# A change to a kernel

A Trainium2 kernel in Tile. Each change is traced through the code before it is run; then its result is given, and at the end why.

## The inputs

From the reference program:

~~~python
D_MODEL = 1024
BATCH = 1
SEQ = 2048
DEPTH = 2
GRID_W = 64
CTX_LEN = 256
N_EVEN = (DEPTH + 1) // 2
N_ODD = DEPTH // 2
NORM_EPS = 1e-6
SSD_WIDTH = D_MODEL
SSD_HEAD_DIM = 64
SSD_HEADS = SSD_WIDTH // SSD_HEAD_DIM
SSD_GROUPS = 4
SSD_STATE = 128
SSD_CONV = 5
SSD_CHUNK = 128
CONV_CH = SSD_WIDTH + 2 * SSD_GROUPS * SSD_STATE
S5_WIDTH = D_MODEL // 2
S5_GROUP = 16
S5_GROUPS = S5_WIDTH // S5_GROUP
S5_STATE = 64
DT_MIN = 1e-3
DT_MAX = 1e-1
EVEN_CUTS = [SSD_WIDTH, SSD_WIDTH + CONV_CH, SSD_WIDTH + CONV_CH + 2 * SSD_HEADS,
             SSD_WIDTH + CONV_CH + 2 * SSD_HEADS + S5_WIDTH]
EVEN_IN = EVEN_CUTS[-1] + S5_WIDTH
EVEN_OUT = SSD_WIDTH + S5_WIDTH
ATTN_HEAD_DIM = 64
ATTN_Q_HEADS = D_MODEL // ATTN_HEAD_DIM
ATTN_KV_HEADS = 4
ATTN_Q_BLOCK = 128
Q_W = ATTN_Q_HEADS * ATTN_HEAD_DIM
KV_W = ATTN_KV_HEADS * ATTN_HEAD_DIM
ODD_CUTS = [Q_W, Q_W + KV_W, Q_W + 2 * KV_W]
ODD_IN = 2 * Q_W + 2 * KV_W
ROPE_PAIRS = ATTN_HEAD_DIM // 4
ROPE_THETA = 10000.0
~~~

The reference program's inputs, by name, type and shape:

~~~text
x: float32 [1, 2048, 1024]
c: float32 [1, 1024]
ctx: float32 [1, 256, 1024]
c_ctx: float32 [1024]
ada_w: float32 [2, 1024, 3072]
ada_b: float32 [2, 3072]
ev_w_in: float32 [1, 1024, 4128]
ev_conv_w: float32 [1, 2048, 5]
ev_conv_b: float32 [1, 2048]
ev_dt_bias: float32 [1, 2, 16]
ev_a_log: float32 [1, 2, 16]
ev_d_ssd: float32 [1, 16]
ev_ssd_norm: float32 [1, 1024]
ev_lam_re: float32 [1, 2, 32, 64]
ev_lam_im: float32 [1, 2, 32, 64]
ev_log_step: float32 [1, 2, 32]
ev_b_re: float32 [1, 32, 64, 16]
ev_b_im: float32 [1, 32, 64, 16]
ev_c_re: float32 [1, 2, 32, 16, 64]
ev_c_im: float32 [1, 2, 32, 16, 64]
ev_d_s5: float32 [1, 512]
ev_glu_w: float32 [1, 512, 512]
ev_glu_b: float32 [1, 512]
ev_w_out: float32 [1, 1536, 1024]
od_w_in: float32 [1, 1024, 2560]
od_q_gain: float32 [1, 64]
od_k_gain: float32 [1, 64]
od_w_out: float32 [1, 1024, 1024]
final_gain: float32 [1024]
~~~

## The kernel

This version passes the check below. Parts that the changes do not touch are left out, as marked.

~~~python
import math
from contextlib import ExitStack
import concourse.bass as bass
import concourse.tile as tile
from concourse import mybir
from concourse._compat import with_exitstack
from concourse.masks import make_identity
F32 = mybir.dt.float32
F32R = mybir.dt.float32r
F16 = mybir.dt.float16
BF16 = mybir.dt.bfloat16
AF = mybir.ActivationFunctionType
# ... lines 13 to 16 left out
P = 128
DM = 1024
KC = DM // P
T = 2304
# ... lines 21 to 25 left out
        self.ctx, self.tc, self.nc, self.I, self.S = ctx, tc, tc.nc, I, S
def sub_lo(eng, lo, full, hi):
    eng.tensor_tensor(out=lo, in0=full, in1=hi.bitcast(F32), op=ALU.subtract)
def mm3(nc, ps, ah, al, bh, bl, n, first=True, last=True):
    for k in range(n):
        nc.tensor.matmul(ps, ah(k), bh(k), start=first and k == 0, stop=False)
        nc.tensor.matmul(ps, ah(k), bl(k), start=False, stop=False)
        nc.tensor.matmul(ps, al(k), bh(k), start=False, stop=last and k == n - 1)
def rms_rstd(E, pool, x, width, tag, junk):
    nc = E.nc
    ss = pool.tile([P, 1], F32, tag=tag + "s", name=tag + "s")
    nc.scalar.activation(out=junk, in_=x, func=AF.Square, accum_out=ss)
    r = pool.tile([P, 1], F32, tag=tag + "r", name=tag + "r")
    nc.gpsimd.tensor_scalar(out=r, in0=ss, scalar1=1.0 / width, scalar2=EPS, op0=ALU.mult, op1=ALU.add)
    nc.gpsimd.tensor_tensor(out=r, in0=r, in1=E.mhalf, op=ALU.pow)
    return r
# ... lines 42 to 46 left out
def modulation(E, parts, width, pool, wps, bufs=2, psbufs=1, ahead=None, bank=None):
    nc, I, S = E.nc, E.I, E.S
    jobs = [dict(layer=l, c=c, col=col) for l, c0, c1, col in parts for c in range(c0, c1, width)]
    n = width // P
    def fetch(j):
        J = jobs[j]
        J["w"] = pool.tile([P, KC, width], F32, tag="adaw", name="adaw", bufs=bufs)
        b, o = divmod(J["c"], 512)
        for ks in (slice(0, KC // 2), slice(KC // 2, KC)):
# ... lines 56 to 63 left out
    def rows(J):
        J["m"] = pool.tile([2, width], F32, tag="modr", name="modr")
        nc.scalar.activation(out=J["m"], in_=J["ps"][0:2, :width], func=AF.Copy)
        c = J["c"] - 2 * DM
        if c >= 0:
            nc.sync.dma_start(out=S["gate"][J["layer"], :, c:c + width], in_=J["m"])
    def turn(J):
        if J["c"] < 2 * DM:
            J["pt"] = wps.tile([P, 4, 2], F32, tag="modt", name="modt", bufs=1)
            for k in range(n):
                nc.tensor.transpose(J["pt"][:, k, :], J["m"][:, k * P:(k + 1) * P], E.ident[0:2, 0:2])
    def store(J):
        if J["c"] < 2 * DM:
            a, k0 = divmod(J["c"] // P, KC)
            nc.vector.tensor_scalar(out=J["col"][:, a, k0:k0 + n], in0=J["pt"][:, :n], scalar1=float(a), scalar2=None,
# ... lines 79 to 89 left out
def late_modulation(E, pool, wps, bank):
    return modulation(E, [(0, 2 * DM, 3 * DM, None), (1, 0, 3 * DM, E.col1)], 256, pool, wps, bank=bank)
def even_projections(E, last):
    nc, I, S, tc = E.nc, E.I, E.S, E.tc
    v, gp = nc.vector, nc.gpsimd
    NT = T // P
    with ExitStack() as ctx:
# ... lines 97 to 103 left out
        tps = ctx.enter_context(tc.tile_pool(name="ev_tp", bufs=3, space=PSUM, reuse_waits="tile"))
# ... lines 105 to 112 left out
        def split(blk):
            wh = wpool.tile([P, KC, P], F32R, tag="wh", name="wh", bufs=4)
            wl = wpool.tile([P, KC, P], F32R, tag="wl", name="wl", bufs=4)
            for h, r in enumerate(raw.pop(blk)):
                ks = slice(h * KC // 2, (h + 1) * KC // 2)
                nc.scalar.activation(out=wh[:, ks], in_=r, func=AF.Copy)
# ... lines 119 to 131 left out
        def to_natural(pool, src, dst, t0, n, c0):
# ... lines 133 to 136 left out
            o = pool.tile([P, 512], F32, tag="nat", name="nat")
# ... lines 138 to 141 left out
        with tc.tile_pool(name="ev_st", bufs=2, reuse_waits="tile") as st:
            X = {}
            def load(ti, queue=nc.sync):
                x = st.tile([P, DM], F32, tag="x", name="x", bufs=3)
# ... lines 146 to 148 left out
            def norm(ti):
                x = X[ti]
                r = rms_rstd(E, st, x, DM, "nx", st.tile([P, 512], F32, tag="nat", name="junk").bitcast(BF16))
                v.tensor_scalar(out=x, in0=x, scalar1=r, scalar2=None, op0=ALU.mult)
            def transposed(ti, q):
                i, t = where[ti]
                s = 1 if i == 0 else 0
                tk = slice(t * P, (t + 1) * P)
                x = X[ti]
                ks = slice(4 * q, 4 * q + 4)
                pt = tps.tile([P, 512], F32, tag="tp", name="tp")
                for k in range(4):
                    nc.tensor.transpose(pt[:, k * P:(k + 1) * P], x[:, (4 * q + k) * P:(4 * q + k + 1) * P], E.ident)
                a = st.tile([P, 4, P], F32, tag="a", name="a")
                for k in range(4):
                    kk = 4 * q + k
                    nc.scalar.activation(out=a[:, k], in_=pt[:, k * P:(k + 1) * P], func=AF.Identity,
# ... lines 166 to 178 left out
            def prepare(n):
                nonlocal ready
                for _ in range(n):
                    if ready < 2 * NT:
                        ti, q = divmod(ready, 2)
# ... lines 184 to 190 left out
            for i, (t0, n) in enumerate(TB):
                for blk in range(4):
# ... lines 193 to 200 left out
                    o = st.tile([P, 512], F32, tag="act", name="act")
                    nc.scalar.activation(out=o[:, :n], in_=ps[:, :n], func=AF.Copy)
                    nc.sync.dma_start(out=S["uT"][blk * P:(blk + 1) * P, t0:t0 + n], in_=o[:, :n])
                    later.append(lambda o=o, t0=t0, n=n, blk=blk: to_natural(st, o, S["un"], t0, n, blk * P))
# ... lines 205 to 211 left out
        def halo(r, n, prev):
            if prev is None:
# ... lines 214 to 234 left out
        def time_step_weights():
# ... lines 236 to 238 left out
            nc.scalar.activation(out=w[0], in_=dr, func=AF.Copy)
# ... lines 240 to 242 left out
        for cb in range(16):
            w = W.pop(cb + 4)
            prev = None
            for i, (t0, n) in enumerate(TB):
# ... lines 247 to 255 left out
                nc.scalar.activation(out=r[:, 2:2 + n], in_=ps[:, :n], func=AF.Copy)
# ... lines 257 to 263 left out
        for i in (2, 1, 0, 4, 3):
# ... lines 265 to 267 left out
            o = cpool.tile([P, 512], F32, tag="act", name="act", bufs=4) if i != 3 else last
# ... lines 269 to 271 left out
    return lambda: nc.sync.dma_start(out=S["dtT"][:, TB[3][0]:TB[3][0] + TB[3][1]], in_=last[0:32])
NCH = T // P
BORDER = [1, 0] + list(range(NCH - 1, 1, -1))
def ssd_prepare(E, sp, bank):
    nc, I, S = E.nc, E.I, E.S
# ... lines 277 to 336 left out
    v.tensor_tensor(out=fl(q), in0=fl(x), in1=fl(lnd), op=ALU.subtract)
# ... lines 338 to 340 left out
    for d in range(2):
# ... lines 342 to 345 left out
        pt = bank()[:, :W1]
        nc.tensor.matmul(pt, ones[:, 2], f1(la), start=True, stop=True)
        yield
        v.tensor_tensor(out=f1(q), in0=pt, in1=f1(x), op=ALU.subtract)
        nc.scalar.activation(out=f1(e), in_=pt, func=AF.Exp)
# ... lines 351 to 353 left out
    v.tensor_tensor(out=fl(lnd), in0=fl(lnd), in1=fl(x), op=ALU.subtract)
# ... lines 355 to 374 left out
    def tile(self, i, shape, dt, name):
        return self.pool.tile(shape, dt, tag=f"g{i}", name=name)
# ... lines 377 to 385 left out
def gate_weights(nc, slots, engines, dst, src, c0):
# ... lines 387 to 394 left out
    for k in range(0, n, 2):
        hi, lo = [w[k // 2] for w in dst]
        fetch(k + 2)
        raw = raws.pop(0)
        nc.scalar.activation(out=hi, in_=raw, func=AF.Copy)
        sub_lo(engines[k // 2 % len(engines)], lo, raw, hi)
# ... lines 401 to 403 left out
def ssd(E, keep, slots):
    nc, I, S, tc = E.nc, E.I, E.S, E.tc
    v, gp = nc.vector, nc.gpsimd
    NBK = 256
    hv = lambda t: t.rearrange("p (h q) -> p h q", q=64)
    with ExitStack() as outer:
# ... lines 410 to 423 left out
        def split_chunk(a, c):
            nc.scalar.activation(out=AH[:, c % 2], in_=a, func=AF.Copy)
# ... lines 426 to 437 left out
        def load_decays(h, pool):
            c, j = divmod(h, 2)
# ... lines 440 to 447 left out
        def mask(h, d):
            c, j = divmod(h, 2)
# ... lines 450 to 453 left out
        def decays(h, d, i0=0, i1=8):
            c, j = divmod(h, 2)
# ... lines 456 to 458 left out
        def both(h):
            c, j = divmod(h, 2)
# ... lines 461 to 467 left out
        def decay(d, c, sin):
            s = xq.tile([P, 1024], F32, tag="s", name="s")
            if sin is not None:
# ... lines 471 to 473 left out
        def state(psum, b, xw, s, first, j):
            ps = psum.tile([P, 512], F32, tag="st", name="st")
# ... lines 476 to 479 left out
            sl = slice(j * 512, (j + 1) * 512)
            if first:
# ... lines 482 to 484 left out
        with ExitStack() as ctx:
            wp = ctx.enter_context(tc.tile_pool(name="sg_w", bufs=1, reuse_waits="tile"))
            sp = ctx.enter_context(tc.tile_pool(name="sg_s", bufs=1, reuse_waits="tile"))
# ... lines 488 to 490 left out
            tps = ctx.enter_context(tc.tile_pool(name="sg_t", bufs=2, space=PSUM, reuse_waits="tile"))
            sps = ctx.enter_context(tc.tile_pool(name="sg_p", bufs=2, space=PSUM, reuse_waits="tile"))
# ... lines 493 to 499 left out
            def load_s5(n):
                tb = slice(n * NBK, (n + 1) * NBK)
# ... lines 502 to 512 left out
            NB_ = T // NBK
            ORDER = list(reversed(range(NB_)))
# ... lines 515 to 525 left out
            def gate_unit(n, o, gT):
                ps = mps.tile([P, 512], F32, tag="mm", name="mm")
                os_ = slice(o * P, (o + 1) * P)
# ... lines 529 to 533 left out
            def activate(n):
# ... lines 535 to 539 left out
                for q in range(2):
                    pt = tps.tile([P, 512], F32, tag="tp", name="tp")
                    for k in range(2):
                        for t in range(2):
                            nc.tensor.transpose(pt[:, (2 * k + t) * P:(2 * k + t + 1) * P],
                                                YT[n][t][:, (2 * q + k) * P:(2 * q + k + 1) * P], E.ident)
                    for k in range(2):
                        kk = 2 * q + k
                        v.scalar_tensor_tensor(out=uT[:, kk], in0=uT[:, kk], scalar=cols[:, kk:kk + 1],
                                               in1=pt[:, k * NBK:(k + 1) * NBK], op0=ALU.mult, op1=ALU.add)
                    ks = slice(2 * q, 2 * q + 2)
# ... lines 551 to 561 left out
                for x, t, r, ks in ge:
                    v.scalar_tensor_tensor(out=x, in0=t, scalar=1.0, in1=x, op0=ALU.add, op1=ALU.mult)
                    nc.scalar.activation(out=yh[:, ks], in_=uT[:, ks], func=AF.Copy)
                    sub_lo(v, yl[:, ks], uT[:, ks], yh[:, ks])
                    yield
            def glu_unit(n, o, gT, out_):
                yh, yl = GLU[n]
                ps = mps.tile([P, 512], F32, tag="mm", name="glu")
                os_ = slice(o * P, (o + 1) * P)
# ... lines 571 to 590 left out
            def sweep_step():
# ... lines 592 to 596 left out
                for j in range(2):
                    state(sps, b, xw, s, sb[0] is None, j)
# ... lines 599 to 631 left out
            for i, n in enumerate(ORDER):
                ahead = lambda j: ORDER[i + j] if i + j < NB_ else None
                gT = sp.tile([P, 4, NBK], F32, tag="gT", name="gT")
                act = activate(n)
                pre = ahead_steps() if i == NB_ - 1 else iter(())
                if i:
                    next(act)
                    if ahead(1) is not None:
                        load_s5(ahead(1))
                for o in range(4):
# ... lines 642 to 655 left out
                    if 2 < i < NB_ - 1 and o == 0:
# ... lines 657 to 660 left out
                if ahead(1) is not None:
                    split_block(ahead(1))
                if ahead(2) is not None:
# ... lines 664 to 677 left out
        with ExitStack() as ctx:
# ... lines 679 to 682 left out
            psum = ctx.enter_context(tc.tile_pool(name="so_p", bufs=2, space=PSUM, reuse_waits="tile"))
# ... lines 684 to 697 left out
            def norm(c):
                C[c]["r"] = rms_rstd(E, yz, C[c]["y"], DM, "yr", C[c]["z"])
# ... lines 700 to 708 left out
            def weights(h):
                c, j = divmod(h, 2)
# ... lines 711 to 734 left out
            def across(c, j, sf):
                D = C[c]
                for d, st in ((0, sf), (1, D["sb"])):
                    if st is None:
                        continue
                    po = psum.tile([P, 512], F32, tag="yo", name="yo")
                    for gg in range(2):
                        g = 2 * j + gg
                        nc.tensor.matmul(po[:, gg * 256:(gg + 1) * 256], D["cT"][:, g], st[:, g * 256:(g + 1) * 256],
# ... lines 744 to 768 left out
            for h in range(NH + 1):
                c, j = divmod(h, 2)
# ... lines 771 to 782 left out
                for u in {NH - 3: (h, h + 1), NH - 2: (h + 1,)}.get(h, (h,)):
                    if 2 < u < NH and h < NH - 1:
                        z_unit(*divmod(u, 2))
# ... lines 786 to 791 left out
                for t in TY.pop(h - 1, ()):
                    cc, jj = divmod(h - 1, 2)
# ... lines 794 to 808 left out
                if live:
                    pd = inner(c, j)
                    if c + 1 < NCH:
                        state(stp, C[c]["b"], C[c]["xw"], SF[c + 1], SF[c] is None, j)
# ... lines 813 to 828 left out
NK = T // 16
# ... lines 830 to 854 left out
def cmul(eng, outr, outi, ar, ai, br, bi, t0, t1):
# ... lines 856 to 860 left out
    tt(out=outr, in0=outr, in1=t0, op=ALU.subtract)
# ... lines 862 to 871 left out
def s5_parameters(E):
    nc, I, S, tc = E.nc, E.I, E.S, E.tc
    v = nc.vector
    with tc.tile_pool(name="s5p", bufs=1, reuse_waits="tile") as sp:
# ... lines 876 to 878 left out
        lr, li, st, ph, r, q = mk("lr"), mk("li"), mk("st"), mk("ph"), mk("r"), mk("q")
        nc.sync.dma_start(out=lr, in_=I["lam_re"])
        nc.sync.dma_start(out=li, in_=I["lam_im"])
        nc.sync.dma_start(out=st, in_=I["log_step"])
# ... lines 883 to 890 left out
        exp_accurate(nc, sp, st, st, [P, NG])
        v.tensor_tensor(out=ph, in0=li, in1=st, op=ALU.mult)
        v.tensor_tensor(out=st, in0=lr, in1=st, op=ALU.mult)
        exp_accurate(nc, sp, st, st, [P, NG])
# ... lines 895 to 902 left out
        sn, cs = mk("sn"), mk("cs")
        nc.scalar.activation(out=sn, in_=r, func=AF.Sin)
        nc.scalar.activation(out=cs, in_=r, func=AF.Sin, scale=0.5)
        v.tensor_tensor(out=cs, in0=cs, in1=cs, op=ALU.mult)
        v.tensor_scalar(out=cs, in0=cs, scalar1=-2.0, scalar2=1.0, op0=ALU.mult, op1=ALU.add)
        ar, ai = PWr[:, 1], PWi[:, 1]
        v.tensor_tensor(out=ar, in0=st, in1=cs, op=ALU.mult)
        v.tensor_tensor(out=ai, in0=st, in1=sn, op=ALU.mult)
# ... lines 911 to 922 left out
        v.tensor_tensor(out=f_i, in0=t0, in1=t1, op=ALU.subtract)
# ... lines 924 to 934 left out
        F, B = slice(0, 64), slice(64, P)
        for w, pb, pc in ((PWr, R["PBr"], R["PCr"]), (PWi, R["PBi"], R["PCi"])):
            v.tensor_copy(pb[F], w[F, 0:16][:, ::-1])
            v.tensor_copy(pb[B], w[B, 0:16])
            v.tensor_copy(pc[F], w[F, 0:17][:, ::-1])
# ... lines 940 to 947 left out
def s5(E, finish, slots):
    nc, I, S, tc = E.nc, E.I, E.S, E.tc
    NB = NG // 8
    F, B = slice(0, 64), slice(64, P)
    v, gp = nc.vector, nc.gpsimd
    with ExitStack() as ctx:
        pp = ctx.enter_context(tc.tile_pool(name="s5par", bufs=1, reuse_waits="tile"))
        RT = pp.tile([P, sum(w for _, w in S5R[2:])], F32, tag="RT", name="RT")
        R = s5_views(RT, S5R[2:])
        uT = pp.tile([P, NG, 2, NK], F32, tag="s5uT", name="s5uT")
        V = pp.tile([P, NK + 1, 2, NG], F32, tag="s5V", name="s5V")
        ctx.enter_context(tc.manual_schedule())
        def ctable(pr, pi, xr, xi, n, conj, o_r, o_i, tile_, engines):
# ... lines 961 to 969 left out
            er.tensor_tensor(out=o_r, in0=o_r, in1=t, op=ALU.add if conj else ALU.subtract)
# ... lines 971 to 973 left out
            ei.tensor_tensor(out=o_i, in0=o_i, in1=t2, op=ALU.subtract if conj else ALU.add)
        with tc.tile_pool(name="s5a", bufs=2, reuse_waits="tile") as sa, tc.tile_pool(name="s5b", bufs=3, space=PSUM, reuse_waits="tile") as bps:
            first = sum(w for _, w in S5R[:4])
            R0 = sa.tile([P, first], F32, tag="R0", name="R0", bufs=1)
            nc.sync.dma_start(out=R0, in_=S["s5r"][:, :first])
            R0 = s5_views(R0, S5R[:4])
            U, US, BM, UV = {}, {}, {}, {}
            def load_u(bt):
                if bt < NB:
                    c0 = P * bt
                    U[bt] = [sa.tile([n, 16, P], F32, tag="u" + c, name="u" + c) for c, n in (("l", P), ("c", KCTX))]
                    for t, rows in zip(U[bt], (slice(NCTX, None), slice(0, NCTX))):
                        nc.sync.dma_start(out=t, in_=S["un"][rows, c0:c0 + P].rearrange("(k s) c -> k s c", s=16))
            def by_group(bt):
                if bt < NB:
                    US[bt] = []
                    for c, t in zip("lc", U.pop(bt)):
                        w = sa.tile([t.shape[0], 8, 16, 16], F32, tag="us" + c, name="us" + c)
                        nc.scalar.activation(out=w, in_=t.rearrange("k s (g j) -> k g s j", j=16), func=AF.Copy)
                        US[bt].append(w.rearrange("k g s j -> k g (s j)"))
                        yield
            def tables_b(j, engines):
                if j < NG // 4:
                    sl = slice(4 * j, 4 * j + 4)
# ... lines 998 to 1000 left out
            def front_u(g):
                if g < NG:
                    us, gl = US[g // 8], g % 8
                    pu = bps.tile([P, 2, NK], F32, tag="pu", name="pu")
                    for sb in range(2):
                        bs = slice(sb * P, (sb + 1) * P)
                        nc.tensor.transpose(pu[:, sb, 0:KCTX], us[1][:, gl, bs], E.ident[:KCTX, :KCTX])
                        nc.tensor.transpose(pu[:, sb, KCTX:], us[0][:, gl, bs], E.ident)
                    v.tensor_copy(uT[:, g], pu)
            def front_b(g):
                if g < NG:
                    pb = bps.tile([P, 2, 2, P], F32, tag="pb", name="pb")
                    for ri, t in enumerate(BM[g // 4]):
                        for sb in range(2):
                            nc.tensor.transpose(pb[:, ri, sb], t[:, g % 4, sb * 8:sb * 8 + 8].rearrange("p s j -> p (s j)"), E.ident)
                    UV[g] = slots.tile(6 + g % 3, [P, 2, 2, P], F32, "bT")
                    nc.scalar.activation(out=UV[g], in_=pb, func=AF.Copy)
            def chunk_inputs(g):
                bT = UV.pop(g)
                pv = bps.tile([P, 2, NK], F32, tag="pv", name="pv", bufs=2)
                for ri in range(2):
                    for sb in range(2):
                        nc.tensor.matmul(pv[:, ri], bT[:, ri, sb], uT[:, g, sb], start=(sb == 0), stop=(sb == 1))
                vo = lambda a, lo, hi: V[a, lo:hi, :, g].rearrange("p k r -> p r k")
                nc.scalar.activation(out=vo(F, 1, NK + 1), in_=pv[F], func=AF.Copy)
                v.tensor_copy(vo(B, 1, KCTX + 1)[:, :, ::-1], pv[B, :, 0:KCTX])
                v.tensor_copy(vo(B, KCTX + 1, NK + 1)[:, :, ::-1], pv[B, :, KCTX:])
# ... lines 1028 to 1062 left out
        def load_tt(g, tt=None):
            if tt is None:
# ... lines 1065 to 1073 left out
        def own_chunk(g):
            py = ps.tile([P, 2, NK], F32, tag="pu", name="py")
# ... lines 1076 to 1078 left out
            nc.scalar.activation(out=uT[:, g], in_=py, func=AF.Copy)
        AHEAD = dict(zip(range(OWN0, NK - 1, 7), [*range(0, 20, 2), 17, *range(20, 28, 2)]))
        EARLY = set(AHEAD.values())
        with tc.tile_pool(name="s5s", bufs=2, reuse_waits="tile") as ss:
# ... lines 1083 to 1085 left out
            def inputs(q):
                for n, t in zip(("bbr", "bbi"), L48):
                    for a, o in ((F, 0), (B, 16), (slice(0, P), 32)):
                        nc.scalar.activation(out=t[a, :, o:o + 16], in_=R[n][a, 4 * q:4 * q + 4], func=AF.Copy)
            def tables(q):
                sl = slice(4 * q, 4 * q + 4)
# ... lines 1092 to 1094 left out
            def tables_mm(q):
                for g in (0, 2):
                    Q = ss.tile([48, 2, 272], F32, tag="Q", name="Q", bufs=2)
                    for gl in range(2):
                        pq = ps.tile([48, 272], F32, tag="pv", name="pq")
                        for ri in range(2):
                            nc.tensor.matmul(pq, L48[ri][:, g + gl], fl(CT[q][ri][:, g + gl], 0, 17), start=(ri == 0), stop=(ri == 1))
                        nc.scalar.activation(out=Q[:, gl], in_=pq, func=AF.Copy)
# ... lines 1103 to 1109 left out
            mods = late_modulation(E, ss, mps, lambda: ps.tile([P, 512], F32, tag="pb", name="modps"))
# ... lines 1111 to 1133 left out
        steps = ssd_prepare(E, ctx.enter_context(tc.tile_pool(name="ssd_p", bufs=1, reuse_waits="tile")),
                            lambda: ps.tile([P, 288], F32, tag="pv", name="prep"))
        def states(q):
            H = sy.tile([P, 2, 4, NK], F32, tag="H", name="H")
            hin = lambda a, lo, hi, ri: V[a, lo:hi, ri, 4 * q:4 * q + 4].rearrange("p k g -> p g k")
            HQ[q] = H
            for ri in range(2):
                nc.scalar.activation(out=H[F, ri], in_=hin(F, 0, NK, ri), func=AF.Copy)
# ... lines 1142 to 1144 left out
        def outputs(g):
            q, gl = divmod(g, 4)
            H = HQ[q]
            py = ps.tile([P, 2, NK], F32, tag="pu", name="py")
# ... lines 1149 to 1157 left out
            else:
                nc.scalar.activation(out=yT, in_=py, func=AF.Copy)
            return yT
        def back(g, yT):
            q, gl = divmod(g, 4)
# ... lines 1163 to 1165 left out
            po = ps.tile([P, 2, 2, P], F32, tag="pb", name="po")
# ... lines 1167 to 1169 left out
            cs = slice(gl * 16, gl * 16 + 16)
            v.tensor_copy(yl[:, :, cs][:, ::-1], po[:, 0].rearrange("p a (t i) -> p (a t) i", i=16))
            nc.scalar.activation(out=yc[:, :, cs][:, ::-1], in_=po[0:KCTX, 1].rearrange("p a (t i) -> p (a t) i", i=16), func=AF.Copy)
# ... lines 1173 to 1178 left out
        def gate_parts():
            hi, lo = E.w1
# ... lines 1181 to 1185 left out
            def split(k):
                for i, w in enumerate(E.w1):
                    w.append(slots.part(2 + 2 * k + i))
                nc.scalar.activation(out=hi[k], in_=raws[k], func=AF.Copy)
                sub_lo(gp, lo[k], raws[k], hi[k])
# ... lines 1191 to 1202 left out
        E.w1, E.a = ([], []), []
# ... lines 1204 to 1211 left out
        for g in range(NG):
# ... lines 1213 to 1228 left out
            if prev:
                back(*prev)
            prev = cur
        back(*prev)
        for _ in steps:
            pass
NQH, NKV, HD = 16, 4, 64
def split_raw(nc, eng, hi, lo, raw):
    nc.scalar.activation(out=hi, in_=raw, func=AF.Copy)
    sub_lo(eng, lo, raw, hi)
def even_output_odd_projections(E, finish, keep):
    nc, I, S, tc = E.nc, E.I, E.S, E.tc
    v, gp = nc.vector, nc.gpsimd
    NT = T // P
    with ExitStack() as ctx:
        tp = ctx.enter_context(tc.tile_pool(name="od_r", bufs=2, reuse_waits="tile"))
        sp = ctx.enter_context(tc.tile_pool(name="od_s", bufs=2, reuse_waits="tile"))
        mps = ctx.enter_context(tc.tile_pool(name="od_p", bufs=5, space=PSUM, reuse_waits="tile"))
        tps = ctx.enter_context(tc.tile_pool(name="od_t", bufs=3, space=PSUM, reuse_waits="tile"))
# ... lines 1248 to 1251 left out
        def load_e(i):
            Y[i] = sp.tile([P, DM], F32, tag="h", name="y")
# ... lines 1254 to 1259 left out
        def load_x(i):
            X[i] = xp.tile([P, DM], F32, tag="x", name="x")
            c0 = i * P - NCTX
            nc.sync.dma_start(out=X[i], in_=I["ctx"][i * P:(i + 1) * P, :] if c0 < 0 else I["x"][c0:c0 + P, :])
        def split_s5(i):
            ch, cl, o = AB[i][2:]
            nc.scalar.activation(out=ch, in_=o, func=AF.Copy)
            sub_lo(gp, cl, o, ch)
        def transpose_y(i, q):
# ... lines 1269 to 1271 left out
            pt = tps.tile([P, 512], F32, tag="tp", name="tp")
            for k in range(4):
                kk = 4 * q + k
                nc.tensor.transpose(pt[:, k * P:(k + 1) * P], Y[i][:, kk * P:(kk + 1) * P], E.ident)
            ks = slice(4 * q, 4 * q + 4)
            p4 = pt.rearrange("p (k t) -> p k t", t=P)
            nc.scalar.activation(out=AB[i][0][:, ks], in_=p4, func=AF.Copy)
# ... lines 1279 to 1298 left out
        def fetch_w(b, k, tag):
            if tag is None:
# ... lines 1301 to 1317 left out
        def split_e(j):
# ... lines 1319 to 1324 left out
            for i in range(2):
                g = cols[:, k + i:k + i + 1]
                nc.scalar.activation(out=eh[:, i], in_=raw[:, i], func=AF.Copy, scale=g)
                v.scalar_tensor_tensor(out=el[:, i], in0=raw[:, i], scalar=g, in1=eh[:, i].bitcast(F32),
                                       op0=ALU.mult, op1=ALU.subtract)
        def gains():
            for i, n in enumerate(("q_gain", "k_gain")):
# ... lines 1332 to 1334 left out
                sw = lambda a: a.rearrange("p (x y c) -> p x y c", x=2, y=2)
                gp.tensor_scalar(out=sw(gn[:, i, 1]), in0=sw(gn[:, i, 0])[:, :, ::-1], scalar1=1.0, scalar2=None, op0=ALU.mult)
# ... lines 1337 to 1342 left out
        def residual(i, c, po):
            cs = slice(c * 512, (c + 1) * 512)
            g = gate[1 if i * P < NCTX else 0]
            t = tp.tile([P, 512], F32, tag="t1", name="t", bufs=3)
            v.tensor_tensor(out=t, in0=po, in1=g[:, cs], op=ALU.mult)
            gp.tensor_tensor(out=X[i][:, cs], in0=X[i][:, cs], in1=t, op=ALU.add)
# ... lines 1349 to 1359 left out
        def rotate(ps, nh, tab, ss):
# ... lines 1361 to 1363 left out
            if tab is None:
# ... lines 1365 to 1374 left out
        def store_split(t1, nb, dh, dl, r0, c0, eng=nc.sync):
            pt = tps.tile([P, 512], F32, tag="tp", name="tp")
            for b in range(nb):
                nc.tensor.transpose(pt[:, b * P:(b + 1) * P], t1[:, b * P:(b + 1) * P], E.ident)
            w = nb * P
            hi = tp.tile([P, 512], F32R, tag="qh", name="qh", bufs=1)
            lo = tp.tile([P, 512], F32R, tag="ql", name="ql", bufs=1)
            nc.scalar.activation(out=hi[:, :w], in_=pt[:, :w], func=AF.Copy)
            sub_lo(v, lo[:, :w], pt[:, :w], hi[:, :w])
            def store():
                for d, t in ((dh, hi), (dl, lo)):
                    eng.dma_start(out=d[r0:r0 + w, c0:c0 + P].rearrange("(b p) t -> p b t", p=P),
                                  in_=t[:, :w].bitcast(F32).rearrange("p (b t) -> p b t", t=P))
            if eng is nc.sync:
# ... lines 1389 to 1392 left out
        def load(ti):
            x = sp.tile([P, DM], F32, tag="h", name="h")
            nc.sync.dma_start(out=x, in_=S["h"][ti * P:(ti + 1) * P, :])
            cs = None
            if ti * P >= NCTX:
                cs = tp.tile([P, 2, HD], F32, tag="cs", name="cs", bufs=1)
                nc.sync.dma_start(out=cs, in_=I["rope"][ti * P - NCTX:(ti + 1) * P - NCTX])
            XS[ti] = (x, cs)
        def prepare_norm(ti):
            x, cs = XS[ti]
# ... lines 1403 to 1406 left out
            r = rms_rstd(E, tp, x.rearrange("p (k c) -> p k c", c=P), DM, "hr", al)
            v.tensor_scalar(out=x, in0=x, scalar1=r, scalar2=None, op0=ALU.mult)
            AS[ti] = (ah, al)
            if cs is not None:
                tabs = tp.tile([P, 2, 2, HD], F32, tag="tabs", name="tabs")
                for i in range(2):
                    gp.tensor_tensor(out=tabs[:, i], in0=cs, in1=gn[:, i], op=ALU.mult)
                TABS[ti] = tabs
        def prepare_transpose(ti, q):
# ... lines 1416 to 1418 left out
            pt = tps.tile([P, 512], F32, tag="tp", name="tp")
            for k in range(4):
                kk = 4 * q + k
                nc.tensor.transpose(pt[:, k * P:(k + 1) * P], x[:, kk * P:(kk + 1) * P], E.ident)
            a = sp.tile([P, 4, P], F32, tag="t2", name="a")
            for k in range(4):
                kk = 4 * q + k
                v.tensor_scalar(out=a[:, k], in0=pt[:, k * P:(k + 1) * P], scalar1=E.col1[:, 1, kk, s:s + 1],
                                scalar2=E.col1[:, 0, kk, s:s + 1], op0=ALU.mult, op1=ALU.add)
            ks = slice(4 * q, 4 * q + 4)
            nc.scalar.activation(out=ah[:, ks], in_=a, func=AF.Copy)
# ... lines 1430 to 1463 left out
        for s_ in (1, 0):
            gate[s_] = ep.tile([P, DM], F32, tag=f"gate{s_}", name=f"gate{s_}")
            nc.sync.dma_start(out=gate[s_], in_=S["gate"][0, s_:s_ + 1].broadcast_to([P, DM]))
# ... lines 1467 to 1532 left out
        for ti in range(NT):
# ... lines 1534 to 1551 left out
            nc.scalar.activation(out=o, in_=ps[:, 256:512], func=AF.Copy)
# ... lines 1553 to 1573 left out
            for b in range(2):
                ps = proj(b)
                run_later(LATE)
                ss = head_norm(ps, 8)
                t1 = rotate(ps, 8, TABS[ti][:, 0], ss)
                later.append(lambda t1=t1, b=b, c0=c0, queue=queue: store_split(
                    t1, 4, S["qh"], S["ql"], b * 512, c0, queue))
                if b == 0 and ti + 1 < NT:
                    prepare_transpose(ti + 1, 0)
                if ti == FIRST:
                    for k in range(0, 4, 2):
                        split_w(4, 4 * b + k, v)
                if ti + 1 == NT:
                    next(scale, None)
            for b in range(2):
                ps = proj(3 + b)
                run_later(0 if b else LATE)
                o = tp.tile([P, 512], F32, tag="t1", name="so", bufs=3)
                nc.scalar.activation(out=o, in_=ps, func=AF.Silu)
                queue.dma_start(out=S["sg"][c0:c0 + P, b * 512:(b + 1) * 512], in_=o)
                if b == 0 and ti + 1 < NT:
                    prepare_transpose(ti + 1, 1)
# ... lines 1596 to 1604 stand in the diff
VPOOL = (0, 2)
LOGP = 12 * math.log(2.0)
NS = T // P
SBANKS = [(0, 512), (512, 512), (1024, 512), (1536, 512), (2048, 256)]
def value_scale(E, pool, spool, psum, vm):
    nc = E.nc
    v = nc.vector
    m = pool.tile([P, 2], F32, tag="vm2", name="m")
    v.tensor_reduce(out=m[:, 0:1], in_=vm[:, 0], axis=AX.X, op=ALU.max)
    v.tensor_reduce(out=m[:, 1:2], in_=vm[:, 1], axis=AX.X, op=ALU.min)
    v.scalar_tensor_tensor(out=m[:, 0:1], in0=m[:, 1:2], scalar=-1.0, in1=m[:, 0:1], op0=ALU.mult, op1=ALU.max)
    one = spool.tile([1, P], F32, tag="vo", name="one", bufs=1)
    nc.gpsimd.memset(one, 1.0)
    yield
    pt = psum.tile([P, 512], F32, tag="tp", name="vt")
    nc.tensor.transpose(pt[0:1, 0:P], m[:, 0:1], E.ident)
    mm = pool.tile([1, 4], F32, tag="vmm", name="mm")
    v.tensor_reduce(out=mm[:, 0:1], in_=pt[0:1, 0:P], axis=AX.X, op=ALU.max)
    v.tensor_scalar(out=mm[:, 0:1], in0=mm[:, 0:1], scalar1=1e-30, scalar2=1e30, op0=ALU.max, op1=ALU.min)
    i32 = mybir.dt.int32
    v.tensor_scalar(out=mm[:, 1:2].bitcast(i32), in0=mm[:, 0:1].bitcast(i32), scalar1=23, scalar2=23,
                    op0=ALU.logical_shift_right, op1=ALU.logical_shift_left)
# ... lines 1627 to 1630 left out
    pb = psum.tile([P, 512], F32, tag="tp", name="vb")
    nc.tensor.matmul(pb[:, 0:2], one, mm[:, 2:4], start=True, stop=True)
    v.tensor_copy(E.vscale, pb[:, 0:2])
def odd_attention(E, out):
    nc, I, S, tc = E.nc, E.I, E.S, E.tc
    v, gp = nc.vector, nc.gpsimd
    with ExitStack() as ctx:
        kp = ctx.enter_context(tc.tile_pool(name="at_k", bufs=2, side="right", reuse_waits="tile"))
        sp = ctx.enter_context(tc.tile_pool(name="at_l", bufs=2, reuse_waits="tile"))
        vp = ctx.enter_context(tc.tile_pool(name="at_v", bufs=1, reuse_waits="tile"))
        pp = ctx.enter_context(tc.tile_pool(name="at_x", bufs=2, reuse_waits="tile"))
        wp = ctx.enter_context(tc.tile_pool(name="at_w", bufs=1, reuse_waits="tile"))
        sps = ctx.enter_context(tc.tile_pool(name="at_s", bufs=1, space=PSUM, reuse_waits="tile"))
        tps = ctx.enter_context(tc.tile_pool(name="at_t", bufs=3, space=PSUM, reuse_waits="tile"))
        ctx.enter_context(tc.manual_schedule())
        QB, QR, SG = {}, {}, {}
        def load_q(j):
            qt, kv = divmod(j, 4)
            qc = slice(qt * P, (qt + 1) * P)
            Q = []
            for n in ("qh", "ql"):
                t = kp.tile([P, 4, P], F32R, tag=n, name=n)
                src = S[n][kv * 256:(kv + 1) * 256, qc].rearrange("(h d) t -> d h t", d=HD)
# ... lines 1654 to 1658 left out
        KS = [(kp if kv < 2 else sp).tile([P, T], F32R, tag=f"KS{kv}", name=f"KS{kv}", bufs=1) for kv in range(NKV)]
        zero = kp.tile([P, 1], F32, tag="zero", name="zero", bufs=1)
        gp.memset(zero, 0.0)
        V2 = vp.tile([P, NS, NKV, 130], F16, tag="V2", name="V2")
        gp.memset(V2[:, :, :, 64:65], 1.0)
        W = {}
        fg = sp.tile([P, DM], F32, tag="fg", name="fg", bufs=1)
        gate = sp.tile([P, DM], F32, tag="h", name="gate", bufs=1)
        def load_keys(kv):
            for i, n in enumerate(("kh", "kl")):
                nc.sync.dma_start(out=KS[kv][64 * i:64 * i + 64].bitcast(F32), in_=S[n][kv * HD:(kv + 1) * HD, :])
        RAWV = vp.tile([P, 4 * KC, 256], F32, tag="wl", name="vraw")
        def load_values():
            for c in range(0, NS, 3):
                nc.sync.dma_start(out=RAWV[:, c:c + 3], in_=S["v"][c * P:(c + 3) * P].rearrange("(c p) e -> p c e", p=P))
        def values(i):
            cs = slice(3 * i, 3 * i + 3)
            x = RAWV[:, cs].rearrange("p c (k d) -> p (c k) d", d=HD)
            vv = V2[:, cs].rearrange("p c k e -> p (c k) e")
            nc.scalar.activation(out=vv[:, :, 0:64], in_=x, func=AF.Copy, scale=E.vscale[:, 0:1])
            if i in VPOOL:
                gp.tensor_scalar(out=x, in0=x, scalar1=E.vscale[:, 0:1], scalar2=0.0, op0=ALU.mult, op1=ALU.add)
                gp.tensor_tensor(out=vv[:, :, 65:129], in0=x, in1=vv[:, :, 0:64], op=ALU.subtract)
            else:
                v.scalar_tensor_tensor(out=vv[:, :, 65:129], in0=x, scalar=E.vscale[:, 0:1], in1=vv[:, :, 0:64],
                                       op0=ALU.mult, op1=ALU.subtract)
        OW = {}
        def out_weights(u, b):
            n = u - 1
            k, half = divmod(n, 2)
            if b == 1 and half == 1 and 0 <= k + 1 < KC:
                OW[k + 1] = sp.tile([P, DM], F32, tag=("oh", "ol")[k % 2], name="wr", bufs=1)
                nc.sync.dma_start(out=OW[k + 1], in_=I["od_wo"][:, k + 1])
            if b == 1 and n == 0:
                for w in ("wh", "wl"):
                    W[w] = (wp if w == "wh" else vp).tile([P, KC, DM], F32R, tag=w, name=w)
            if b == 3 and 0 < n <= 2 * KC:
                kk, h = divmod(n - 1, 2)
                cs = slice(h * 512, h * 512 + 512)
                split_raw(nc, v, W["wh"][:, kk, cs], W["wl"][:, kk, cs], OW[kk][:, cs])
            if b == 3 and 0 <= n < 2 * KC:
                cs = slice(half * 512, half * 512 + 512)
                gp.tensor_tensor(out=OW[k][:, cs], in0=OW[k][:, cs], in1=gate[:, cs], op=ALU.mult)
        QT = [None] * 16
        UN = {}
        NB_ = len(SBANKS)
        todo, small = [], []
        def unit(u):
            return u // 16, (u // 4) % 4, u % 4
        def s_step(u, b):
            qt, kv, hh = unit(u)
            if b == 0:
                if hh == 0 and u // 4 + 1 < 64:
                    load_q(u // 4 + 1)
                UN[u] = dict(mx=kp.tile([P, 8], F32, tag="mx", name="mx", bufs=4),
                             st=pp.tile([P, T], F32, tag="st", name="st", bufs=3))
            st, mx = UN[u]["st"], UN[u]["mx"]
            Q = QB[u // 4]
            c0, n = SBANKS[b]
            ps = sps.tile([P, 512], F32, tag="s", name="s", bufs=3)
            for i in range(2):
                nc.tensor.matmul(ps[:, :n], Q[i][:, hh], KS[kv][:, c0:c0 + n], start=(i == 0), stop=(i == 1))
            v.tensor_tensor_reduce(out=st[:, c0:c0 + n], in0=ps[:, :n], in1=zero.to_broadcast([P, n]), scale=1.0,
                                   scalar=NEG if b == 0 else mx[:, b - 1:b], op0=ALU.add, op1=ALU.max,
                                   accum_out=mx[:, b:b + 1])
            if b == NB_ - 1:
                v.tensor_scalar(out=mx[:, 6:7], in0=mx[:, 4:5], scalar1=-1.0, scalar2=LOGP, op0=ALU.mult, op1=ALU.add)
        def exp_step(u, b):
            if b not in EXPS:
                return
# ... lines 1729 to 1734 stand in the diff
            pt = tps.tile([P, 512], F32, tag="tp", name="tp")
            for k in range(n // P):
                if k == n // P - 1:
                    between()
# ... lines 1739 to 1776 stand in the diff
                QR[kv % 2] = sp.tile([P, 4, 130], F32, tag="r", name="r")
            R = QR[kv % 2]
            nc.scalar.activation(out=R[:, hh, 0:129], in_=pv[:, 0:129], func=AF.Copy)
            if hh == 3:
                oc = QT[qt][:, kv * 256:(kv + 1) * 256].rearrange("p (h d) -> p h d", d=HD)
                rs = sp.tile([P, 4, 1], F32, tag="rs", name="rs")
                v.reciprocal(rs, R[:, :, 64:65])
                v.tensor_scalar(out=rs, in0=rs, scalar1=E.vscale[:, 1:2], scalar2=None, op0=ALU.mult)
                of = QT[qt][:, kv * 256:(kv + 1) * 256]
                sgk = SG[qt][:, kv * 256:(kv + 1) * 256]
                small.extend([
                    lambda: gp.tensor_tensor(out=oc, in0=R[:, :, 0:64], in1=R[:, :, 65:129], op=ALU.add),
                    lambda: gp.tensor_tensor(out=oc, in0=oc, in1=rs.to_broadcast([P, 4, HD]), op=ALU.mult),
                    lambda: gp.tensor_tensor(out=of, in0=of, in1=sgk, op=ALU.mult)])
            del UN[u]
            if u % 16 == 15:
                todo.extend(finish(qt))
        def finish(qt):
            qc = slice(qt * P, (qt + 1) * P)
            o = QT[qt]
            F = {}
            def tr(q):
                if q == 0:
                    F["h"] = sp.tile([P, DM], F32, tag="h", name="h", bufs=1)
                    nc.sync.dma_start(out=F["h"], in_=S["h"][NCTX + qt * P:NCTX + (qt + 1) * P, :])
                    F["oh"] = sp.tile([P, KC, P], F32R, tag="oh", name="oh", bufs=1)
                    F["ol"] = sp.tile([P, KC, P], F32R, tag="ol", name="ol", bufs=1)
                pt = tps.tile([P, 512], F32, tag="tp", name="tp")
                for k in range(4):
                    kk = 4 * q + k
                    nc.tensor.transpose(pt[:, k * P:(k + 1) * P], o[:, kk * P:(kk + 1) * P], E.ident)
                ks = slice(4 * q, 4 * q + 4)
                p4 = pt.rearrange("p (k t) -> p k t", t=P)
                nc.scalar.activation(out=F["oh"][:, ks], in_=p4, func=AF.Copy)
                sub_lo(v, F["ol"][:, ks], p4, F["oh"][:, ks])
            def mm(c, k):
                cs = slice(c * 512, (c + 1) * 512)
                if k == 0:
                    F["po"] = sps.tile([P, 512], F32, tag="s", name="po", bufs=3)
                po, oh, ol = F["po"], F["oh"], F["ol"]
                wh, wl = W["wh"][:, k, cs], W["wl"][:, k, cs]
                nc.tensor.matmul(po, oh[:, k], wh, start=(k == 0), stop=False)
                nc.tensor.matmul(po, oh[:, k], wl, start=False, stop=False)
                nc.tensor.matmul(po, ol[:, k], wh, start=False, stop=(k == KC - 1))
# ... lines 1821 to 1833 stand in the diff
        last = NU * NB_
        load_keys(0)
        load_values()
        for kv in range(1, NKV):
# ... lines 1838 to 1862 stand in the diff
                todo.pop(0)()
        while small:
            small.pop(0)()
        while todo:
            todo.pop(0)()
SCRATCH = {
    "aT": (KC, P, T), "uT": (512, T), "un": (T, 512), "xn": (T, 1024), "bn": (T, 512),
    "bT": (512, T), "cT": (512, T), "dtT": (32, T),
    "gate": (2, 2, DM), "acs": (2, NCH, 16, P), "y": (T, 1024), "sb": (NCH, P, 1024), "s5o": (512, T),
    "ssdr": (P, 4, 2 * NCH * 16), "E": (NG, 16, ESZ), "s5r": (P, sum(w for _, w in S5R)), "y5": (T, 512), "h": (T, 1024),
    "qh": (1024, 2048), "ql": (1024, 2048), "kh": (256, T), "kl": (256, T), "v": (T, 256), "sg": (2048, 1024),
}
@with_exitstack
def tile_hybrid(ctx, tc, I, out, phases=None, preload=None, dumps=None):
    nc = tc.nc
    on = lambda p: phases is None or p in phases
    dpool = ctx.enter_context(tc.tile_pool(name="scratch", bufs=1, space=DRAM, reuse_waits="tile"))
    S = {k: dpool.tile(list(s), F32, tag=k, name=k) for k, s in SCRATCH.items()}
    for k, ap in (preload or {}).items():
        nc.sync.dma_start(out=S[k], in_=ap)
    E = Env(ctx, tc, I, S)
    const = ctx.enter_context(tc.tile_pool(name="const", bufs=1, reuse_waits="tile"))
    E.const = const
    E.ident = const.tile([P, P], F32, tag="ident", name="ident")
    make_identity(nc, E.ident)
    E.mhalf = const.tile([P, 1], F32, tag="mhalf", name="mhalf")
    nc.gpsimd.memset(E.mhalf, -0.5)
    E.vscale = const.tile([P, 2], F32, tag="vscale", name="vscale")
    E.sc = const.tile([P, KC, 2], F32, tag="sc", name="sc")
    E.col0 = const.tile([P, 2, KC, 2], F32, tag="col0", name="col0")
    E.col1 = const.tile([P, 2, KC, 2], F32, tag="col1", name="col1")
    nc.sync.dma_start(out=E.sc, in_=I["cc"])
    nc.scalar.activation(out=E.sc, in_=E.sc, func=AF.Silu)
    with ExitStack() as start:
# ... lines 1897 to 1902 left out
        if on("M"):
            steps = modulation(E, [(0, 0, 2 * DM, E.col0)], 512, mp, mps, 4, 2, 2)
# ... lines 1905 to 1910 left out
    with tc.tile_pool(name="dts", bufs=1, side="right", reuse_waits="tile") as dts:
# ... lines 1912 to 1914 left out
        slots = Slots(early.enter_context(tc.tile_pool(name="slots", bufs=1, reuse_waits="tile")))
# ... lines 1916 to 1919 left out
    if on("N") and not on("S"):
        with tc.tile_pool(name="mod_s", bufs=2, reuse_waits="tile") as mp, tc.tile_pool(name="mod_p", bufs=2, space=PSUM, reuse_waits="tile") as mps:
            for f in late_modulation(E, mp, mps):
                f()
    if on("B") and not on("S"):
        with tc.tile_pool(name="pr_s", bufs=1, reuse_waits="tile") as mp, tc.tile_pool(name="pr_p", bufs=2, space=PSUM, reuse_waits="tile") as mps:
            for _ in ssd_prepare(E, mp, lambda: mps.tile([P, 288], F32, tag="pv", name="prep")):
                pass
    with ExitStack() as keep:
        last = ssd(E, keep, slots) if on("B") else [lambda: None] * 3
        early.close()
        if on("C"):
            even_output_odd_projections(E, last, keep)
        else:
            for f in last:
                f()
    if on("F"):
# ... lines 1937 to 1949 left out
def _prep(inputs):
# ... lines 1951 to 1975 left out
    L["ev_cols"] = np.concatenate([f["ev_d_s5"][0].reshape(4, P), f["ev_glu_b"][0].reshape(4, P),
                                   f["ev_ssd_norm"][0].reshape(8, P)]).T
# ... lines 1978 to 1993 left out
    arrays, I = {}, {}
    for name, a in _prep(inputs).items():
        arrays[f"in_{name}_dram"] = a
        I[name] = nc.dram_tensor(f"in_{name}_dram", a.shape, mybir.dt.from_np(a.dtype), kind="ExternalInput").ap()
# ... lines 1998 to 2002 left out
~~~

## The check

Each version is built for the chip and then run in the instruction-level simulator with its race detector on. The run must end, and the outputs must be finite and agree with the reference within bounds. A version can fail by a data race, a semaphore race, a deadlock, NaN or inf, wrong values, a read of memory that it has not written, or a refusal by the build. The simulator fills memory that was never written with NaN and refuses most reads of bytes that still belong to an earlier tile. Tile gives a tile its slot at its first write; tiles of one tag take their slots in the order in which the code first writes them, while other ready work may be reordered; a deadlock over slots is found when the kernel is built.

## Change 1, to the kernel above

~~~diff
--- before.py
+++ after.py
@@ -1596,9 +1596,9 @@
         run_later()
         nc.scalar.activation(out=tp.tile([P, 8], F32, tag="ss", name="e", bufs=3)[:, 0:1], in_=E.mhalf[:, 0:1], func=AF.Exp)
 NEG = -3.4e38
-POOL_BANKS = (0, 2)
-EXPS = {1: (0, 1024), 4: (1024, 1280)}
-PVD, HB = 4, 8
+EXPS = {0: (0, 1024), 2: (1024, 1280)}
+DW, DB, NSTEP = 1024, 2, 1
+HB = 4
 SMALLB = (1, 3)
 VSTEP = 5
 LATE = 1
@@ -1729,6 +1729,19 @@
             st, mx = UN[u]["st"], UN[u]["mx"]
             c0, n = EXPS[b]
             nc.scalar.activation(out=st[:, c0:c0 + n], in_=st[:, c0:c0 + n], func=AF.Exp, bias=mx[:, 6:7])
+        def n_step(u, b):
+            if b == NSTEP:
+                UN[u]["nat"] = pp.tile([P, 2, DW], F16, tag="nat", name="nat", bufs=2)
+            nat = UN[u]["nat"]
+            k = b - NSTEP
+            if k < DW // 512:
+                cs = slice(k * 512, (k + 1) * 512)
+                p = UN[u]["st"][:, cs]
+                gp.tensor_scalar(out=nat[:, 0, cs], in0=p, scalar1=1.0, scalar2=0.0, op0=ALU.mult, op1=ALU.add)
+                gp.tensor_tensor(out=nat[:, 1, cs], in0=p, in1=nat[:, 0, cs], op=ALU.subtract)
+            else:
+                UN[u]["T"] = pp.tile([P, 2 * DW // P, P], F16, tag="T", name="T", bufs=2)
+                nc.sync.dma_start_transpose(out=UN[u]["T"], in_=nat.rearrange("p a c -> p (a c)"))
         def t_step(u, b, between):
             st = UN[u]["st"]
             c0, n = SBANKS[b]
@@ -1739,38 +1752,36 @@
                 nc.tensor.transpose(pt[:, k * P:(k + 1) * P], st[:, c0 + k * P:c0 + (k + 1) * P], E.ident)
             hi = pp.tile([P, 512], F16, tag="hi", name="hi", bufs=HB)
             lo = pp.tile([P, 512], F16, tag="lo", name="lo", bufs=HB)
-            if b in POOL_BANKS:
-                p = pp.tile([P, 512], F32, tag="p", name="p")
-                nc.scalar.activation(out=p[:, :n], in_=pt[:, :n], func=AF.Copy)
-                gp.tensor_scalar(out=hi[:, :n], in0=p[:, :n], scalar1=1.0, scalar2=0.0, op0=ALU.mult, op1=ALU.add)
-                gp.tensor_tensor(out=lo[:, :n], in0=p[:, :n], in1=hi[:, :n], op=ALU.subtract)
-            else:
-                nc.scalar.activation(out=hi[:, :n], in_=pt[:, :n], func=AF.Copy)
-                v.tensor_tensor(out=lo[:, :n], in0=pt[:, :n], in1=hi[:, :n], op=ALU.subtract)
+            nc.scalar.activation(out=hi[:, :n], in_=pt[:, :n], func=AF.Copy)
+            v.tensor_tensor(out=lo[:, :n], in0=pt[:, :n], in1=hi[:, :n], op=ALU.subtract)
             UN[u][b] = (hi, lo)
         def pv_step(u, b):
             qt, kv, hh = unit(u)
-            if b == 0:
+            if b == DB:
                 UN[u]["pv"] = sps.tile([P, 130], F32, tag="pv", name="pv", bufs=2)
             pv = UN[u]["pv"]
-            hi, lo = UN[u][b]
             c0, n = SBANKS[b]
             for k in range(n // P):
                 c = c0 // P + k
-                cs = slice(k * P, (k + 1) * P)
-                sw = c > 0 and k == n // P - 1
-                for w in (1, 0) if sw else (0, 1):
+                if b < DB:
+                    hi, lo = [UN[u]["T"][:, i * (DW // P) + c, :] for i in range(2)]
+                else:
+                    hi, lo = [t[:, k * P:(k + 1) * P] for t in UN[u][b]]
+                first = b == DB and k == 0
+                end = b == DB - 1 and k == n // P - 1
+                for w in (0, 1) if first else (1, 0) if k == n // P - 1 else (0, 1):
                     if w == 0:
-                        nc.tensor.matmul(pv[:, 0:129], hi[:, cs], V2[:, c, kv, 0:129], start=(c == 0), stop=(c == NS - 1))
+                        nc.tensor.matmul(pv[:, 0:129], hi, V2[:, c, kv, 0:129], start=first, stop=end)
                     else:
-                        nc.tensor.matmul(pv[:, 0:65], lo[:, cs], V2[:, c, kv, 0:65], start=False, stop=False)
+                        nc.tensor.matmul(pv[:, 0:65], lo, V2[:, c, kv, 0:65], start=False, stop=False)
         def pv_end(u, b):
             qt, kv, hh = unit(u)
-            if b < NB_ - 1:
+            if b != DB - 1:
                 return
             pv = UN[u]["pv"]
+            if u % 16 == 3:
+                QT[qt] = sp.tile([P, DM], F32, tag="o", name="o", bufs=1)
             if u % 16 == 0:
-                QT[qt] = sp.tile([P, DM], F32, tag="o", name="o")
                 SG[qt] = sp.tile([P, DM], F32, tag="sg", name="sg", bufs=1)
                 nc.sync.dma_start(out=SG[qt], in_=S["sg"][qt * P:(qt + 1) * P, :])
             if hh == 0:
@@ -1821,13 +1832,13 @@
                 if k == KC - 1:
                     v.tensor_tensor(out=F["h"][:, cs], in0=po, in1=F["h"][:, cs], op=ALU.add)
             def norm():
-                F["r"] = rms_rstd(E, sp, F["h"], DM, "fr", o)
+                F["r"] = rms_rstd(E, sp, F["h"].rearrange("p (k c) -> p k c", c=P), DM, "fr", F["oh"])
             def end(c):
                 h, cs = F["h"], slice(c * 512, (c + 1) * 512)
                 v.scalar_tensor_tensor(out=h[:, cs], in0=h[:, cs], scalar=F["r"], in1=fg[:, cs], op0=ALU.mult, op1=ALU.mult)
                 if c:
                     nc.sync.dma_start(out=out[qc, :], in_=h)
-            return ([lambda: None] * 4 + [lambda q=q: tr(q) for q in range(2)]
+            return ([lambda: None] * 3 + [lambda q=q: tr(q) for q in range(2)]
                     + [lambda c=c, k=k: mm(c, k) for c in range(2) for k in range(KC)]
                     + [norm, lambda: end(0), lambda: end(1)])
         NU = 256
@@ -1838,25 +1849,30 @@
             load_keys(kv)
         nc.sync.dma_start(out=gate, in_=S["gate"][1, 0:1].broadcast_to([P, DM]))
         nc.sync.dma_start(out=fg, in_=I["final_gain"].broadcast_to([P, DM]))
-        for i in range(-2 * NB_, last + PVD + 2):
+        TSTEP = {0: 2, 1: 3, 2: 4}
+        PVSTEP = {0: (1, 0), 1: (1, 1), 2: (0, 2), 3: (0, 3), 4: (0, 4)}
+        for i in range(-2 * NB_, last + 3):
             u, b = divmod(i, NB_)
             if 0 <= i + VSTEP < NS // 3:
                 values(i + VSTEP)
             out_weights(u, b)
             if i + 2 * NB_ < last:
                 s_step(u + 2, b)
-            pvs = [divmod(j, NB_) for j in ((i - PVD - 1, i - PVD) if i % 2 else ()) if 0 <= j < last]
+            back, pb = PVSTEP[b]
+            pu = u - back if 0 <= u - back < NU else None
             def products():
-                for j in pvs:
-                    pv_step(*j)
-            if 0 <= i < last:
-                t_step(u, b, products)
+                if pu is not None:
+                    pv_step(pu, pb)
+            if 0 <= u < NU and b in TSTEP:
+                t_step(u, TSTEP[b], products)
             else:
                 products()
-            for j in pvs:
-                pv_end(*j)
-            if 0 <= i + NB_ < last:
+            if pu is not None:
+                pv_end(pu, pb)
+            if 0 <= u + 1 < NU:
                 exp_step(u + 1, b)
+                if NSTEP <= b <= NSTEP + DW // 512:
+                    n_step(u + 1, b)
             if small and b in SMALLB:
                 small.pop(0)()
             if todo and i % 3 == 0:
~~~

### Trace

1. The hunks, in order.
 - Constants: `POOL_BANKS` and `PVD` go. `EXPS` becomes trips 0 and 2, `HB` 8→4, and `DW, DB, NSTEP = 1024, 2, 1` are new.
 - `n_step` is new: tags `nat` and `T` (F16, bufs=2), two gpsimd ops per 512 columns, one transposing DMA on sync.
 - `t_step`: the gpsimd branch and tag `p` go.
 - `pv_step`: the accumulation starts at block 2 and ends at block 1, with operands from `T` or hi/lo.
 - `pv_end`: acts at `b == DB - 1`. `QT` is created at `u % 16 == 3` with bufs=1. `SG` stays at `u % 16 == 0`, bufs=1.
 - `norm`: junk is `F["oh"]`. `finish` has three pads instead of four.
 - Main loop: `TSTEP` and `PVSTEP` set the order, with i from -10 to last+2.

2. Are the probabilities written before `n_step` reads them? `s_step(u + 2, b)` finishes unit 1 at i=-1. `exp_step(1, 0)` runs at i=0 on columns 0–1023, and `mx[:, 6:7]` was made at i=-1. `n_step(1, ...)` runs at b=1 (0–511), b=2 (512–1023) and b=3 (DMA). Unit 0 takes the same steps at u=-1. At u=255, `u + 1 < NU` stops both. The exp of 1024–2303 comes at b=2, before the next unit's `t_step` at b=0. Closed.

3. Does `T` have the layout the matmul needs? `nat` flattens to [128, 2048] F16. Its sixteen 128-column blocks become `T[:, j, :]`, with key on the partition and query on the free axis. Block `i * 8 + c` selects hi (i=0) or lo (i=1) of chunk c, which agrees with `hi[:, k*P:(k+1)*P]`. The Trainium skill's DMA page asks for HWDGE, a 2-byte dtype, an SBUF destination and partitions in multiples of 16, and warns about two transposing streams. This one is issued only from sync, with 128 partitions and fp16. The gpsimd operands are all SBUF.

4. Accumulation. Unit u runs blocks 2, 3, 4 at its own b=2, 3, 4, then blocks 0, 1 at u+1, b=0, 1. `first` is block 2, k=0, with hi ahead of lo over 0:129. `end` is block 1, k=3, with order (1, 0), so hi carries the stop. All 18 chunks appear once. Only `tag="pv"` holds this group, and its two slots cover the overlap. PSUM banks stay 3 + 2 + 3 = 8.

5. Rotation of slots.
 - hi/lo: three per unit. The fifth tile arrives at u+1, b=1 and takes block 2's slot, last read at u, b=2.
 - `st`: unit u+2 takes unit u-1's slot, last read at u-1, b=2.
 - `T`: unit u+2's tile is written at u+1, b=3, after unit u's reads at u+1, b=0 and 1.
 - `nat`: reused two units later, after its DMA.
 - Space: `nat` and `T` add 16 KiB. hi/lo give back 8 KiB, `p` 4 KiB and `o` 4 KiB, so the net is zero.

6. V2 is read first at i=2, chunks 8–11. `values(i + VSTEP)` runs groups 0–5 at i=-5 to 0. Closed.

7. `QT` with one slot. Unit 15 ends at trip (16, 1), i=81. Pads pop at 81, 84, 87; `tr(0)` at 90, `tr(1)` at 93. The next `o` is first written by a small item after unit 19 ends, i=101. For the next two blocks `tr(1)` comes at 174 and 255, against 181 and 261. `norm` no longer touches `o`. `F["oh"]` as [P, 8, 128] is free of matmul reads by then. Closed.

8. Early `tr(0)` against the weights: `OW[7]` carries tag `oh` and is last read at u=17, b=3, i=88. `F["oh"]` is first written at 90. `gate` (tag `h`) is last read at i=83, and `F["h"]` is written at 90. Closed, narrowly.

9. `SG` with one slot: is the old tile read out before the new one is loaded? Unit 15's `pv_end` at i=81 extends `small` by three. Pops occur at `b in SMALLB`: i=81 (b=1) takes the first, i=83 (b=3) the second, i=86 (b=1) the third. The third is `gp.tensor_tensor(out=of, in0=of, in1=sgk, op=ALU.mult)`, which reads the old `SG`. Unit 16's `pv_end` also runs in trip 86, since 16+1=17, b=1 gives 5·17+1=86. It creates `SG[1]` and issues `nc.sync.dma_start(out=SG[qt], ...)`. In the loop body `pv_end(pu, pb)` stands above `small.pop(0)()`. The first write of the new `sg` therefore precedes the last read of the old one.

10. Was this order so before? There, unit 15's last block j=79 fell at odd i=83, with pops at 83, 86, 88. Unit 16's j=84 fell at i=89. The last read came one trip ahead of the load. The change reverses that.

11. Consequence. `tag="sg"` has bufs=1, and a tile's release depends on all its accessors, the later gpsimd multiply included. The DMA needs that slot. `tc.manual_schedule()` is on for this function, so the written order is kept. If that order is global, the DMA waits for a release that stands behind it, and the build finds the deadlock. If only each queue's order is kept, the multiply does not depend on the DMA and sync simply waits. The scheduler's body is not printed, so this point is not fully settled. It repeats at every 16-unit boundary.

12. The end: i=1281 finishes unit 255, then `small` drains before `todo`. Closed.

13. Weighing: arithmetic, layout, space and the other rotations hold. The one reversed order is `SG`, written for the next query block before its previous contents have had their last read, on a single slot. The forecast is a slot deadlock at build, with some chance that per-queue ordering lets it through.

Verdict before the run: it deadlocks (chance of passing: 32 in 100).

### Result

The version passed the check. It also gave the right result on a Trainium2 chip.

## Why change 1 passed

A near version deadlocked:

~~~text
DeadlockException: Deadlock detected!
Tile oh_23020 (needed by I-23027, InstActivation from kernel.py::1820) is waiting for a slot of tag 'oh' (without tag= or offset=, a tile's tag is its name) of pool 'at_l' (bufs=1); all of that tag's slots are held by wr_22664.
Tile s_23091 (needed by I-23092, InstMatmult from kernel.py::1720) is waiting for a slot of tag 's' (without tag= or offset=, a tile's tag is its name) of pool 'at_s' (bufs=3); all of that tag's slots are held by s_23031, s_23045, s_23062.
If the tiles on a line above must be live at the same time, raise bufs= for their tag or give some of them another tag.
  line 2014, in kernel: with _tile.TileContext(nc) as tc:
~~~

From that version to this one:

~~~diff
--- before.py
+++ after.py
@@ -1780,6 +1780,7 @@
                 return
             pv = UN[u]["pv"]
+            if u % 16 == 3:
+                QT[qt] = sp.tile([P, DM], F32, tag="o", name="o", bufs=1)
             if u % 16 == 0:
-                QT[qt] = sp.tile([P, DM], F32, tag="o", name="o", bufs=1)
                 SG[qt] = sp.tile([P, DM], F32, tag="sg", name="sg", bufs=1)
                 nc.sync.dma_start(out=SG[qt], in_=S["sg"][qt * P:(qt + 1) * P, :])
@@ -1838,5 +1839,5 @@
                 if c:
                     nc.sync.dma_start(out=out[qc, :], in_=h)
-            return ([lambda: None] * 2 + [lambda q=q: tr(q) for q in range(2)]
+            return ([lambda: None] * 3 + [lambda q=q: tr(q) for q in range(2)]
                     + [lambda c=c, k=k: mm(c, k) for c in range(2) for k in range(KC)]
                     + [norm, lambda: end(0), lambda: end(1)])
~~~

The tightest place is the reuse of tag `oh` in pool `at_l`, where `bufs=1`. `OW[7]` is the last weight tile (name `wr`) to use it; `F["oh"]` comes next. `OW[7]` is last read by `split_raw` at n=16, that is u=17, b=3, i=88, and its first instruction is `nc.scalar.activation`. The first write of `F["oh"]` is also a ScalarE activation, in `tr(0)`.

Unit 15 ends at i=81, and `todo` pops when `i % 3 == 0`. With `[lambda: None] * 3` the pads go at 81, 84 and 87, and `tr(0)` comes at 90, after 88. With `* 2` it comes at 87. The activation then waits for a slot whose last ScalarE reader stands behind it on the same queue. The message fits: an `InstActivation` needs `oh_23020`, and the slot is held by `wr_22664`. That this `wr` is `OW[7]` is likely. The line on tag `s` is likely a consequence: score tiles back up.

`SG` is also overtaken, at i=86, yet it holds. Its load sits on sync and the old tile's last reader on gpsimd, so the load only waits; nothing printed ahead of that multiply needs the load.

The rule, from the code and message: with the written order kept per engine, a first write must not precede the slot's last reader on that engine.

The trace in hindsight. Step 11 did not settle its point: "If that order is global, the DMA waits for a release that stands behind it". It left open whether the written order binds across engines, and the last step leaned on the wrong branch. The Trainium skill's architecture page says each engine has its own instruction stream and synchronises with others only through semaphores. On that footing, `nc.sync.dma_start(out=SG[qt], ...)` can wait while gpsimd runs `in1=sgk`. The printed code shows that the multiply needs only earlier gpsimd results and the `SG` tile already loaded.

Steps 9 and 10 count correctly: the load and the third pop share trip 86, and previously the load came at 89 after a pop at 88.

Step 8 found the real margin, 88 against 90, but closed it on trip numbers alone. It did not name that the first read of `OW[7]` in that `split_raw` and the first write of `F["oh"]` in `tr(0)` are both ScalarE activations, which is what makes the wrong order there fatal; the reversed order on `SG` lies across two queues and is harmless.

To carry over. When a change shifts when a single-slot tag is reused under a manual schedule, compare the trip of the new tile's first write with that of the old tile's last read, and name the engine of each. A reversed order on one queue deadlocks; across queues it deadlocks only if the late reader in turn depends on the waiting instruction or something behind it.
